# A change to a kernel

A Trainium2 kernel in raw Bass. Each change is traced through the code before it is run; then its result is given, and at the end why.

## The inputs

From the reference program:

~~~python
D_MODEL = 1024
BATCH = 1
SEQ = 1024
DEPTH = 1
DEC_BATCH = 8
DEC_SEQ = 4
PAST_LEN = 512
PAGE_SIZE = 128
NSA_HEADS = 8
NSA_KV_HEADS = 2
NSA_GROUP = NSA_HEADS // NSA_KV_HEADS
NSA_HEAD_DIM = 64
NSA_WIDTH = NSA_HEADS * NSA_HEAD_DIM
NSA_KV_WIDTH = NSA_KV_HEADS * NSA_HEAD_DIM
CMP_BLOCK = 32
CMP_STRIDE = 16
CMP_HIDDEN = 2 * NSA_HEAD_DIM
SEL_BLOCK = 64
SEL_TOPN = 16
WINDOW = 512
GLA_HEADS = 4
GLA_KEY_WIDTH = D_MODEL // 2
GLA_VAL_WIDTH = D_MODEL
GLA_DK = GLA_KEY_WIDTH // GLA_HEADS
GLA_DV = GLA_VAL_WIDTH // GLA_HEADS
GLA_GATE_RANK = 16
GLA_GATE_TAU = 16.0
GLA_CHUNK = 32
Q_BLOCK = 128
NORM_EPS = 1e-6
NEG_INF = -1e30
TINY = 1e-30
FORCE_BONUS = 1e4
IN_SIZES = (NSA_WIDTH, 6 * NSA_KV_WIDTH, 3 * NSA_HEADS, NSA_WIDTH, GLA_KEY_WIDTH, GLA_KEY_WIDTH, GLA_VAL_WIDTH, GLA_GATE_RANK, GLA_VAL_WIDTH, 2 * D_MODEL)
D_IN = NSA_WIDTH * 2 + 6 * NSA_KV_WIDTH + 3 * NSA_HEADS + 2 * GLA_KEY_WIDTH + 2 * GLA_VAL_WIDTH + GLA_GATE_RANK + 2 * D_MODEL
~~~

The reference program's inputs, by name, type and shape:

~~~text
x_prompt: float32 [1, 1024, 1024]
x_sample: float32 [8, 4, 1024]
cache_k_cmp: float32 [1, 40, 128, 2, 64]
cache_v_cmp: float32 [1, 40, 128, 2, 64]
cache_k_slc: float32 [1, 40, 128, 2, 64]
cache_v_slc: float32 [1, 40, 128, 2, 64]
cache_k_win: float32 [1, 8, 512, 2, 64]
cache_v_win: float32 [1, 8, 512, 2, 64]
state_gla: float32 [1, 8, 4, 128, 256]
page_table: int32 [8, 4]
norm_g: float32 [1, 1024]
w_in: float32 [1, 1024, 6952]
phi_k_pe: float32 [1, 32, 64]
phi_k_w1: float32 [1, 2048, 128]
phi_k_w2: float32 [1, 128, 64]
phi_v_pe: float32 [1, 32, 64]
phi_v_w1: float32 [1, 2048, 128]
phi_v_w2: float32 [1, 128, 64]
gla_alpha_up: float32 [1, 16, 512]
gla_alpha_b: float32 [1, 512]
gla_norm_g: float32 [1, 256]
w_branch_a: float32 [1, 512, 1024]
w_branch_b: float32 [1, 1024, 1024]
w_out: float32 [1, 1024, 1024]
final_norm_g: float32 [1024]
~~~

## The kernel

This version passes the check below. Parts that the changes do not touch are left out, as marked.

~~~python
from contextlib import ExitStack
import concourse.bass as bass
from concourse import mybir
F32 = mybir.dt.float32
FR = mybir.dt.float32r
I32 = mybir.dt.int32
ALU = mybir.AluOpType
ACT = mybir.ActivationFunctionType
AX = mybir.AxisListType.X
P = 128
D = 1024
KT = D // P
SEQ = 1024
PT = SEQ // P
DB, DS = 8, 4
ST = DB * DS
TILES = PT + 1
TOK = SEQ + ST
NF = TOK // 3
PAST, PAGE, NPAGES, NPOOL = 512, 128, 4, 40
H, G, R, HD = 8, 2, 4, 64
CB, CS = 32, 16
NCP = (SEQ - CB) // CS + 1
NCS = (PAST + DS - CB) // CS + 1
WIN = 512
GH, DK, DV = 4, 128, 256
RANK, TAU = 16, 16.0
CH = 32
EPS, BIG, TINY = 1e-6, 1e30, 1e-30
# ... lines 30 to 34 left out
def slope_of(r, g):
    return 2.0 ** -(R * g + r + 1)
def hybrid_step(nc, a, outs):
# ... lines 38 to 47 left out
    def sem(name):
        if name not in sem_names:
            sem_names[name] = spare.pop() if spare else ctx.enter_context(
                nc.semaphore(name if stage == 0 else f"{name}_{stage}"))
        return sem_names[name]
# ... lines 53 to 59 left out
    def at(name, shape, offset, dt=F32):
        return nc.alloc_sbuf_tensor_at(name, shape, dt, offset=SB0 + offset)
# ... lines 62 to 68 left out
    with ctx:
        ps = ctx.enter_context(nc.psum_tensor("ps", [P, 8, 512], F32))
        ident = at("ident", [P, P], 0)
# ... lines 72 to 80 left out
        RING = HH + 67584
# ... lines 82 to 84 left out
        REST = RING + 28672
# ... lines 86 to 88 left out
        NP = 44
# ... lines 90 to 106 left out
        NK = PAST + ST
# ... lines 108 to 123 left out
        tiles = [Tile("key", j, w_cols(w_in, C_KV + P * c)) for j, c in enumerate((0, 1, 2, 4, 3, 5))]
# ... lines 125 to 140 left out
        class Ring:
# ... lines 142 to 147 left out
            def start(self, eng, c):
                t = self.tiles[c]
                view = self.raw[:, c % self.nraw, 0:t.kt * t.m].rearrange("p (k c) -> p k c", c=t.m)
                for rows, col, n, src in t.parts:
                    eng.dma_start(view[rows, :, col:col + n], src).then_inc(sem(f"{self.of}w_loaded{c % self.nraw}"), 16)
# ... lines 153 to 163 left out
            def low(self, dve, c):
# ... lines 165 to 184 left out
        qT = at("qT", [P, R, TOK], REST)
        kT = at("kT", [P, 2, TOK], REST + 16896)
        vtok = at("vtok", [P, TILES, 256], REST + 25344)
# ... lines 188 to 210 left out
        w1 = at("w1", [P, 16, P], REST + 43008)
# ... lines 212 to 218 left out
        def w1_high(act, kv):
            act.wait_ge(sem("w1_loaded"), 16 * (kv + 1))
            for j in range(2):
                nc.scalar.activation(w1H[j][:, :, :], w1[:, 8 * j:8 * j + 8, :], ACT.Copy).then_inc(sem("w1_high"), 1)
        def bias_rows(dve, link, kv):
# ... lines 224 to 226 left out
            for s in range(16):
                col = pe2[:, kv, s:s + 1]
# ... lines 229 to 240 left out
        NU = 3 * NP
        unit = {"pe": 0, "act": 0, "dve": 0, "sp": 0}
# ... lines 243 to 254 left out
        def units(name, count):
            first = unit[name]
            unit[name] = min(NU, first + count)
            return range(first, unit[name])
        def pe_units(pe, count=1):
            for u in units("pe", count):
                c, n, t, bank = unit_of(u)
                if n == 0:
                    pe.wait_ge(sem("w_low"), c + 1)
                if u >= 2:
                    unit_out(pe, u - 2)
                ring.products(c, n, bank, hH, hL).then_inc(sem("u_done"), 1)
        def act_units(act, count=1):
            for u in units("act", count):
                c, n, t, bank = unit_of(u)
                act.wait_ge(sem("u_done"), u + 1)
                slot_stored(act, u)
                func = ACT.Sigmoid if t.kind in ("za", "zb", "ma", "mb") else ACT.Copy
                nc.scalar.activation(stg[:, u % NSTG, :], ps[:, bank, 0:NF], func,
                                     scale=DK ** -0.5 if t.kind == "gq" else 1.0).then_inc(sem("f_act"), 1)
                if n == 2 and c + 2 < NT:
                    ring.high(act, c + 2)
        def dve_units(dve, count=1):
            for u in units("dve", count):
                c, n, t, bank = unit_of(u)
                if t.kind in ("za", "zb"):
                    dve.wait_ge(sem("f_act"), u + 1)
                    z, x = stg[:, u % NSTG, :], ps[:, bank, 0:NF]
                    if t.kind == "za":
                        ins = nc.vector.tensor_tensor(z, x, z, ALU.mult)
                    else:
                        ins = nc.vector.scalar_tensor_tensor(out=z, in0=x, scalar=gn_col[:, t.i % 2:t.i % 2 + 1], in1=z,
                                                             op0=ALU.mult, op1=ALU.mult)
                    ins.then_inc(sem("f_dve"), 1)
                if n == 2 and c + 2 < NT:
                    ring.low(dve, c + 2)
        def sp_units(sp, count=1):
            for u in units("sp", count):
                c, n, t, bank = unit_of(u)
                if n == 0 and c + 3 < NT:
                    ring.load(sp, c + 3)
                unit_out(sp, u)
                sp.dma_start(p_spill[c - FIRST][:, NF * n:NF * n + NF], stg[:, u % NSTG, :])\
                    .then_inc(sem(f"p_stored{u % NSTG}"), 16)
# ... lines 299 to 306 left out
        def _(pe):
# ... lines 308 to 380 left out
        def _(pool):
            pool.memset(ssq, 1.0).then_inc(sem("consts"), 1)
            for m in (ident, tri):
                pool.memset(m[:, :], 0.0 if m is ident else 1.0).then_inc(sem("consts0"), 1)
# ... lines 385 to 400 left out
            for r in range(R):
                for g in range(G):
                    pool.memset(slope[:, G * r + g:G * r + g + 1], slope_of(r, g)).then_inc(sem("slopes"), 1)
# ... lines 404 to 419 left out
        def _(dve):
# ... lines 421 to 495 left out
        def _(act):
# ... lines 497 to 544 left out
            for c in range(FIRST):
                for t in keys_turned(c):
                    n = rows_of(t)
                    act.wait_ge(sem("tok_done"), t + 1)
                    nc.scalar.activation(vtok[0:n, t, :], ps[0:n, 7, 0:256], ACT.Copy).then_inc(sem("v_copied"), 1)
# ... lines 550 to 557 left out
                if t.kind == "q":
                    dst, scale = qT[:, t.i, :], qs_col[:, t.i:t.i + 1]
                else:
                    dst, scale = fm_tile(t.i), 1.0
                nc.scalar.activation(split3(dst), banks(c % 2, t.m), ACT.Copy, scale=scale).then_inc(sem("t_act"), 1)
# ... lines 563 to 572 left out
        def _(sp):
# ... lines 574 to 588 left out
            def store_tokens():
                for j, (pd, sd) in enumerate(((p_kc, s_kc), (p_vc, s_vc), (p_ks, s_ks), (p_kw, s_kw),
                                              (p_vs, s_vs), (p_vw, s_vw))):
                    src, col = (ktok, P * j) if j < 4 else (vtok, P * (j - 4))
# ... lines 593 to 632 left out
        def _(pe):
# ... lines 634 to 645 left out
            def hidden(st):
# ... lines 647 to 658 left out
                first = 0 if half == 0 else 4
# ... lines 660 to 709 left out
        def _(pool):
# ... lines 711 to 744 left out
        def _(dve):
# ... lines 746 to 804 left out
            for g in range(G):
                rows = slice(HD * g, HD * g + HD)
# ... lines 807 to 826 left out
            for g in range(G):
                rows = slice(HD * g, HD * g + NCP)
                c = slice(HD * g, HD * g + HD)
                nc.vector.tensor_copy(vc[rows, c], ps[rows, 1, c]).then_inc(sem("c2_copied"), 1)
# ... lines 831 to 834 left out
        def _(act):
# ... lines 836 to 851 left out
            def activations(st):
# ... lines 853 to 858 left out
                spans += [(ps[:, 0, P + 32 * NB * g:P + 32 * NB * g + 32 * NB].rearrange("p (b c) -> p b c", b=NB)
                           [:, :, 0:NCS], 128 + NS2 * g + NSH * half, NB) for g in range(G)]
                for src, c0, n in spans:
                    for i, func in enumerate((ACT.Identity, ACT.Sigmoid)):
                        dst = hid[:, i, c0:c0 + NCP] if n == 1 else \
                            hid[:, i, c0:c0 + NSH].rearrange("p (b c) -> p b c", b=NB)
                        nc.scalar.activation(dst, src, func, bias=cbias[:, kv:kv + 1]).then_inc(sem("hid_read"), 1)
# ... lines 866 to 869 left out
            act_units(act)
# ... lines 871 to 873 left out
            act_units(act)
            kX_high(1)
            activations(1)
            act_units(act)
            batches(2)
            w1_high(act, 1)
            act_units(act, 3)
            activations(2)
            batches(3)
            act_units(act)
# ... lines 884 to 886 left out
            act_units(act, 3)
        @block.sync
        def _(sp):
# ... lines 890 to 892 left out
            sp.dma_start(grow, gate_spill.rearrange("(q b) x t c -> (b x t) q c", q=2)).then_inc(sem("grow_loaded"), 16)
            sp_units(sp, 6)
            sp.wait_ge(sem("hid_done"), 2)
            load_w1(sp, 1)
            sp_units(sp, 12)
# ... lines 898 to 907 stand in the diff
        cdist = at("cdist", [P, 2, 512], REST + 96288)
        tmp = at("tmp", [P, 2, 512], REST + 96288)
# ... lines 910 to 920 stand in the diff
        ZU = [(0, 2), (1, 2)] + [(gp, br) for gp in range(2) for br in range(2)]
        PU = [(gp, br) for gp, br in ZU if br < 2]
        def fetch_pages(eng, n, which, dst):
            gp, br = PU[n]
# ... lines 925 to 928 left out
            for b in range(NB):
                B = NB * gp + b
                if br == 0:
                    ins = eng.indirect_dma_start(
                        dst[:, b, :], None, a[f"cache_{which}_slc"].rearrange("o n (s j) g d -> (o n s) (j g d)", j=4),
                        bass.IndirectOffsetOnAxis(ap=idx[:, B:B + 1], axis=0))
                else:
# ... lines 936 to 957 stand in the diff
        def _(pe):
            def cmp_scores(i):
                if i >= 2:
                    pe.wait_ge(sem("cmp_scored"), i - 1)
                for r in range(R):
                    mm = nc.tensor.matmul(ps[:, i % 2, P * r:P * r + P], qT[:, r, P * i:P * i + P],
                                          kc[:, r, :, :].rearrange("p g c -> p (g c)"), start=True, stop=True)
                mm.then_inc(sem("cmp_qk"), 1)
            def cmp_turn(i):
# ... lines 967 to 969 left out
                for r in range(R):
                    mm = nc.tensor.transpose(ps[:, 4 + i % 2, P * r:P * r + P], cP[:, i % 2, P * r:P * r + P],
                                             ident[:, :])
                mm.then_inc(sem("cmp_T"), 1)
            def cmp_values(i):
# ... lines 975 to 977 left out
                nc.tensor.matmul(ps[:, 6 + i % 2, :], vc[:, :], pPT[:, i % 2, 0, :], start=True, stop=True)\
# ... lines 979 to 981 left out
            pe_units(pe, 3)
            for i in range(PT + 1):
                if i < PT:
                    cmp_turn(i)
                if i + 2 < PT:
                    cmp_scores(i + 2)
# ... lines 988 to 1037 stand in the diff
                pe.wait_ge(sem("pT_act"), min(last_cut(4 * j + 3) + 2, ncut))
                for br in range(2):
                    for i in range(2):
                        col = P * (2 * br + i)
                        for g in range(G):
                            mm = nc.tensor.matmul(ps[HD * g:HD * g + HD, 4, col:col + P],
                                                  wcol[:, j % 2, g, br, i:i + 1].to_broadcast([P, HD]), ident[:, :],
# ... lines 1045 to 1061 stand in the diff
        def _(pool):
            link = linker(pool, "pool_link")
            for s in cleared:
                pool.sem_clear(s)
            nc.gpsimd.memset(aupR[:, :], 0.0).then_inc(sem("aup_zero"), 1)
            for i in range(PT):
# ... lines 1068 to 1073 left out
                nc.gpsimd.affine_select(out=v, in_=v, compare_op=ALU.is_ge, fill=BIG, base=P * i - (CB - 1),
# ... lines 1075 to 1078 left out
            bs, bw = dist[:, 0:SEQ], dist[:, SEQ:SEQ + P]
            link(nc.gpsimd.iota(bs, pattern=[[-1, SEQ]], base=SEQ - P, channel_multiplier=1,
                                allow_small_or_imprecise_dtypes=True))
            link(nc.gpsimd.affine_select(out=bw, in_=bs[:, SEQ - P - WIN:SEQ - WIN], compare_op=ALU.is_gt,
                                         fill=BIG, base=0, pattern=[[1, P]], channel_multiplier=-1))
            nc.gpsimd.affine_select(out=bs[:, SEQ - P:SEQ], in_=bs[:, SEQ - P:SEQ], compare_op=ALU.is_ge,
                                    fill=BIG, base=0, pattern=[[-1, P]], channel_multiplier=1)\
                .then_inc(sem("dist_ready"), 1)
            def add(j):
# ... lines 1088 to 1090 left out
                pool.wait_ge(sem("O_out"), j + 1)
                link(nc.gpsimd.tensor_tensor(t[:, 0:2 * P], t[:, 0:2 * P], t[:, 2 * P:4 * P], ALU.add))
                nc.gpsimd.tensor_tensor(o, o, t[:, 0:2 * P], ALU.add).then_inc(sem("o_added"), 1)
            pool.wait_ge(sem("cmp_out"), PT)
            for j in range(4 * R - 2):
                add(j)
            pool.wait_ge(sem("w_low"), NT)
            fetch_pages(pool, 0, "k", raw[:, :, :].rearrange("p n (b c) -> p (n b) c", c=512))
            add(4 * R - 2)
            pool.wait_ge(sem("u_done"), NU)
# ... lines 1101 to 1103 left out
        def _(dve):
# ... lines 1105 to 1108 left out
            def cmp_score(i):
# ... lines 1110 to 1114 left out
                nc.vector.tensor_tensor(t, ps[:, i % 2, :], cdist[:, i % 2, :], ALU.add).then_inc(sem("cmp_scored"), 1)
# ... lines 1116 to 1122 left out
            def cmp_weights(i):
# ... lines 1124 to 1131 left out
                link(nc.vector.tensor_reduce(l, v8(e), AX, ALU.add))
                link(nc.vector.tensor_scalar(l, l, TINY, None, ALU.max))
                link(nc.vector.reciprocal(l, l))
                link(nc.vector.tensor_tensor(rg(l), rg(l), gate[:, i, 0:8].rearrange("p (g r) -> p r g", g=G), ALU.mult))
                if i >= 2:
                    dve.wait_ge(sem("cmp_T"), i - 1)
# ... lines 1138 to 1140 left out
            cmp_weights(0)
            cmp_weights(1)
            dve_units(dve, 3)
            for i in range(PT):
                if i + 2 < PT:
# ... lines 1146 to 1176 stand in the diff
                    dve.wait_ge(sem("w_spread"), j - 1)
                dve.wait_ge(sem("probs"), 8 * j + 8)
                for g in range(G):
                    l, w = lcol[:, j % 2, g, :, :], wcol[:, j % 2, g, :, :]
                    link(nc.vector.tensor_scalar(w, l, TINY, None, ALU.max))
                    link(nc.vector.reciprocal(w, w))
                    ins = nc.vector.tensor_tensor(w, w, gate[:, 2 * ip:2 * ip + 2, 8 + R * g + r:24:8].rearrange(
                        "p i b -> p b i"), ALU.mult)
                    if g == 0:
                        link(ins)
                ins.then_inc(sem("w_ready"), 1)
            def drain(j):
                dve.wait_ge(sem("w_copied"), j + 1)
                dve.wait_ge(sem("av_done"), last_cut(4 * j + 3) + 1)
                nc.vector.tensor_tensor(tmp[:, j % 2, :], tmp[:, j % 2, :], ps[:, 6 + j % 2, :], ALU.mult)\
                    .then_inc(sem("O_out"), 1)
            def decode_queries():
                dve.wait_ge(sem("Qb_zero"), 1)
                for r in range(R):
                    for g in range(G):
                        rows = slice(HD * g, HD * g + HD)
                        c0 = DS * R * g + DS * r
                        nc.vector.tensor_scalar(Qb[rows, :, c0:c0 + DS],
                                                qT[rows, r, SEQ:TOK].rearrange("p (b t) -> p b t", t=DS),
# ... lines 1201 to 1217 stand in the diff
        @block.scalar
        def _(act):
            copy = lambda dst, src: nc.scalar.activation(dst, src, ACT.Copy)
            def cmp_exp(i):
                act.wait_ge(sem("cmp_sub"), i + 1)
                if i >= 2:
                    act.wait_ge(sem("cmp_probs"), i - 1)
                nc.scalar.activation(cE[:, i % 2, :], cD[:, i % 2, :], ACT.Exp, scale=-1.0).then_inc(sem("cmp_exp"), 1)
            def cmp_copy(i):
                act.wait_ge(sem("cmp_T"), i + 1)
                if i >= 2:
                    act.wait_ge(sem("cmp_av"), i - 1)
                copy(pPT[:, i % 2, 0, :], ps[:, 4 + i % 2, :]).then_inc(sem("cmp_pT"), 1)
# ... lines 1231 to 1236 left out
            act_units(act, 3)
            for i in range(PT):
# ... lines 1239 to 1242 left out
                    cmp_store(i - 1)
                act_units(act)
            cmp_store(PT - 1)
            act_units(act)
            act.wait_ge(sem("aup_loaded"), 48)
# ... lines 1248 to 1280 stand in the diff
        @block.sync
        def _(sp):
            sp.wait_ge(sem("aup_zero"), 1)
# ... lines 1284 to 1290 stand in the diff
            sp.wait_ge(sem("o_added"), 4 * R)
        spare.extend(cleared)
        kp = [at("kp0", [P, 4, 512], RING), at("kp1", [P, 4, 512], HH)]
        kpT = at("kpT", [P, 2, NB, 512], HH + 24576)
        zbias = at("zbias", [P, 2, 2, NK], HH + 40960)
# ... lines 1296 to 1301 left out
        orow = at("orow", [P, 2, HD], 212064)
        w0, w1 = (zcol[:, c:c + 1] for c in (9, 10))
# ... lines 1304 to 1512 left out
        def gates_out(act, h):
# ... lines 1514 to 1518 left out
            if h < EARLY:
                for n in range(3):
                    act.wait_ge(sem("g_done"), 3 * h + n + 1)
                    nc.scalar.activation(zl[:, NF * n:NF * n + NF], ps[:, gate_bank(h, n), 0:NF], ACT.Identity,
                                         bias=ab_col[:, h:h + 1]).then_inc(sem("zl_part" if n < 2 else "zl_copied"), 1)
# ... lines 1524 to 1527 left out
        def log1p(act, h):
            act.wait_ge(sem("minus_abs"), h + 1)
            nc.scalar.activation(ls[:, :], ls[:, :], ACT.Exp).then_inc(sem("act_link"), 1)
            act.wait_ge(sem("act_link"), h + 1)
            nc.scalar.activation(ls[:, :], ls[:, :], ACT.Ln, bias=1.0).then_inc(sem("log1p_ready"), 1)
        def exps(act, h):
# ... lines 1534 to 1536 left out
            nc.scalar.activation(eb[:, :], bsum[:, :], ACT.Exp, scale=1.0 / TAU).then_inc(sem("from_act"), 1)
            nc.scalar.activation(e1[:, :], bsum[:, :], ACT.Exp, scale=-1.0 / TAU).then_inc(sem("from_act"), 1)
        def tail_exps(act, h):
            act.wait_ge(sem("to_act"), 2 * h + 2)
            nc.scalar.activation(ls[:, :], ls[:, :], ACT.Exp, scale=1.0 / TAU).then_inc(sem("from_act"), 1)
# ... lines 1542 to 1561 left out
        def _(pe):
# ... lines 1563 to 1575 left out
            def scores(u):
                gp, br = ZU[u]
                if br < 2:
                    u2 = PU.index(ZU[u])
                    pe.wait_ge(sem("kpT_copied"), NB * (u2 + 1))
                if u >= 1:
                    pe.wait_ge(sem("z_scored"), u)
                for b in range(NB):
                    rows = slice(32 * b, 32 * b + 32)
                    q = Qb[:, NB * gp + b, :]
                    if br == 2:
                        mm = nc.tensor.matmul(ps[rows, 0, 0:NCS], q, kcs[:, NB * gp + b, :], start=True, stop=True)
                    else:
                        nc.tensor.matmul(ps[rows, 0, 0:PAST], q, kpT[:, u2 % 2, b, :], start=True, stop=True)
                        mm = nc.tensor.matmul(ps[rows, 1, 0:ST], q, kT[:, br, SEQ:TOK], start=True, stop=True)
                mm.then_inc(sem("z_qk"), 1)
            def turn_probs(u):
# ... lines 1593 to 1597 left out
                if br == 2:
                    mm = nc.tensor.transpose(ps[0:NCS, 7, 0:P], zP[:, u % 2, 0:NCS], ident[:, :])
                else:
                    for j in range(4):
                        nc.tensor.transpose(ps[:, 7, P * j:P * j + P], zP[:, u % 2, P * j:P * j + P], ident[:, :])
                    mm = nc.tensor.transpose(ps[0:ST, 6, 2 * P:3 * P], zP[:, u % 2, PAST:NK], ident[:, :])
                mm.then_inc(sem("zPT_done"), 1)
            def values(u):
                gp, br = ZU[u]
                pe.wait_ge(sem("zPT_copied"), u + 1)
                if br == 2:
                    for b in range(NB):
                        rows = slice(32 * b, 32 * b + 32)
                        mm = nc.tensor.matmul(ps[rows, 6, 0:P], zPT[0:NCS, 0, rows], vcs[:, NB * gp + b, :],
                                              start=True, stop=True)
                else:
                    u2 = PU.index(ZU[u])
                    pe.wait_ge(sem(f"vp_loaded{u2 % 2}"), 16 * NB * (u2 // 2 + 1))
                    for j in range(5):
                        for b in range(NB):
                            rows = slice(32 * b, 32 * b + 32)
                            if j < 4:
                                mm = nc.tensor.matmul(ps[rows, 6, 0:P], zPT[:, j, rows],
                                                      vp[:, u2 % 2, b, P * j:P * j + P], start=(j == 0), stop=False)
                            else:
# ... lines 1623 to 1629 stand in the diff
            unit_out(pe, NU - 2)
            unit_out(pe, NU - 1)
            gates(pe, 0)
            pe.wait_ge(sem("O_out"), 4 * R)
            for u in range(len(ZU)):
# ... lines 1635 to 1637 left out
                if u + 1 < len(ZU):
                    scores(u + 1)
                values(u)
# ... lines 1641 to 1657 left out
        def _(pool):
# ... lines 1659 to 1663 left out
            link(nc.gpsimd.tensor_scalar(zx[:, :], zx[:, :], t_row, None, ALU.add))
            new = slice(PAST, NK)
# ... lines 1666 to 1687 left out
            link(nc.gpsimd.affine_select(out=tris[:, :].rearrange("p (b t) -> p b t", t=DS),
                                         in_=tris[:, :].rearrange("p (b t) -> p b t", t=DS), compare_op=ALU.is_ge,
                                         fill=0.0, base=0, pattern=[[-DS, DB], [0, DS]], channel_multiplier=1))
# ... lines 1691 to 1694 left out
            for n in range(2):
                pool.wait_ge(sem(f"p_stored{n}"), 16 * ((NU - n + NSTG - 1) // NSTG))
# ... lines 1697 to 1700 left out
        def _(dve):
            link = linker(dve, "dve_link")
            link(nc.vector.memset(orow[:, :, :], 0.0))
            def score(u):
                gp, br = ZU[u]
                nk = NCS if br == 2 else NK
                dve.wait_ge(sem("z_qk"), u + 1)
                if u >= 2:
                    dve.wait_ge(sem("z_probs"), u - 1)
                    dve.wait_ge(sem("z_bias"), u - 1)
                nc.vector.tensor_tensor_reduce(
                    zS[:, u % 2, 0:nk], ps[:, 0:2, :].rearrange("p a c -> p (a c)")[:, 0:nk],
                    zcb if br == 2 else zbias[:, gp, br, :], 1.0, 3e38, ALU.add, ALU.min, zmin[u % 2])\
                    .then_inc(sem("z_scored"), 1)
# ... lines 1715 to 1765 left out
            for n in range(NSTG):
                dve.wait_ge(sem(f"p_stored{n}"), 16 * ((NU - n + NSTG - 1) // NSTG))
# ... lines 1768 to 1772 left out
        def _(act):
            copy = lambda dst, src: nc.scalar.activation(dst, src, ACT.Copy)
            def probs(u):
                br = ZU[u][1]
                nk = NCS if br == 2 else NK
# ... lines 1778 to 1807 left out
        def _(sp):
            sp.dma_start(o_spill[:, R - 1, :], oTn[:, R - 1, :]).then_inc(sem("o_spilled"), 16)
            for n in range(NSTG):
                sp.wait_ge(sem(f"p_stored{n}"), 16 * ((NU - n + NSTG - 1) // NSTG))
# ... lines 1812 to 1820 left out
            for gp in range(2):
                sp.wait_ge(sem("z_out"), max(u for u, unit in enumerate(ZU) if unit[0] == gp) + 1)
# ... lines 1823 to 1825 left out
        def _(pe):
            def diagonal_products(h, t):
                i, bank, c0 = h % 2, t // 4, P * (t % 4)
                past = (Q0[i][:, t, :], Q1[i][:, t, :], qd[i][:, P * t + 3 * CH:P * t + P])
                for x in range(4):
                    rows = slice(CH * x, CH * x + CH)
# ... lines 1832 to 1835 left out
                for x in range(4):
                    rows = slice(CH * x, CH * x + CH)
# ... lines 1838 to 1841 left out
            def core(h):
                i = h % 2
                last = h + 1 == GH
# ... lines 1845 to 1916 left out
                for q in range(2):
                    for x in range(4):
                        rows = slice(32 * x, 32 * x + ST)
# ... lines 1920 to 2000 left out
        def _(pool):
# ... lines 2002 to 2023 left out
            for f in range(KT):
                pool.wait_ge(sem("mix_low"), f + 1)
                nc.gpsimd.tensor_copy(mixS[:, f, 0:ST], mixL[f][:, SEQ:TOK].bitcast(F32)).then_inc(sem("mixS_ready"), 1)
        @block.vector
        def _(dve):
# ... lines 2029 to 2053 left out
            def sample_states(h):
                dve.wait_ge(sem("su_done"), h + 1)
                for b in range(DB):
                    s = state_of(h)[:, b, :]
                    nc.vector.scalar_tensor_tensor(out=s, in0=s,
                                                   scalar=ebs[:, h % 2, DS * b + DS - 1:DS * b + DS],
                                                   in1=ps[:, (3, 4, 5, 7)[b % 4], DV * (b // 4):DV * (b // 4) + DV],
                                                   op0=ALU.mult, op1=ALU.add).then_inc(sem("sS_ready"), 1)
# ... lines 2062 to 2169 left out
            for f in range(KT):
# ... lines 2171 to 2176 left out
                nc.vector.tensor_tensor(x, x, ta[f][:, :], ALU.add).then_inc(sem("mixed"), 1)
# ... lines 2178 to 2187 left out
            def y_add(n):
# ... lines 2189 to 2193 left out
                if order[n] == PT:
                    dve.wait_ge(sem("y_moved"), 1)
                    link(nc.vector.tensor_tensor(y, ps[0:m, b:b + 2, :].rearrange("p a c -> p (a c)"), x, ALU.add))
                    nc.vector.tensor_tensor(y, y, ysum[:, :], ALU.add).then_inc(sem("y_added"), 1)
# ... lines 2198 to 2204 left out
                nc.vector.tensor_tensor(y[:, 0:512], ps[:, b, :], x[:, 0:512], ALU.add).then_inc(sem("y_added"), 1)
# ... lines 2206 to 2209 left out
                nc.vector.tensor_tensor(y[:, 512:D], ps[:, b + 1, :], x[:, 512:D], ALU.add).then_inc(sem("y_added"), 1)
            def y_finish(n):
                m = rows_of(order[n])
                ss, r = fst[0:m, 2 * n:2 * n + 1], fst[0:m, 2 * n + 1:2 * n + 2]
                if n < TILES - 1:
                    dve.wait_ge(sem("y_squared"), n + 1)
                    nc.vector.tensor_scalar(r, ss, 1.0 / D, EPS, ALU.mult, ALU.add).then_inc(sem("y_var"), 1)
                else:
                    dve.wait_ge(sem("y_squared"), n + 2)
                    dve.wait_ge(sem("half_var"), 1)
                    nc.vector.scalar_tensor_tensor(out=r, in0=ss, scalar=1.0 / D, in1=fst[:, 20:21], op0=ALU.mult,
                                                   op1=ALU.add).then_inc(sem("y_var"), 1)
# ... lines 2222 to 2232 left out
        def _(act):
# ... lines 2234 to 2351 left out
        def _(sp):
# ... lines 2353 to 2357 left out
            for h in range(GH):
# ... lines 2359 to 2374 left out
                if h + 2 == GH:
                    sp.wait_ge(sem("elem_done"), GH)
                    for r in range(R):
                        sp.dma_start(oF[:, r, 0:SEQ], o_spill[:, r, :]).then_inc(sem(f"oF_loaded{r}"), 16)
# ... lines 2379 to 2473 left out
~~~

## The check

Each version is built for the chip and then run in the instruction-level simulator with its race detector on. The run must end, and the outputs must be finite and agree with the reference within bounds. A version can fail by a data race, a semaphore race, a deadlock, NaN or inf, wrong values, a read of memory that it has not written, or a refusal by the build. The simulator fills memory that was never written with NaN and refuses most reads of bytes that still belong to an earlier tile.

## Change 1, to the kernel above

~~~diff
--- before.py
+++ after.py
@@ -898,10 +898,10 @@
             sp.wait_ge(sem("grow_loaded"), 16)
         joined.close()
         cleared = retire()
-        NSP = 3
+        NBLK = 24
         NPT = 2
         oTn = at("oTn", [P, R, SEQ], REST + 34560)
-        sP = at("sP", [P, NSP, G, SEQ], REST + 50944)
+        sP = at("sP", [P, G, NBLK * P], REST + 50944)
         dist = at("dist", [P, SEQ + P], REST + 75520)
         stat = at("stat", [P, 96], REST + 80128)
         Qb = at("Qb", [P, DB, 32], REST + 80512)
@@ -910,11 +910,11 @@
         pPT = at("pPT", [P, NPT, G, 512], REST + 100384)
         aupR = at("aupR", [P, GH * DK], RING + 8192)
         aupS = at("aupS", [P, GH * DK], REST + 81600, FR)
-        cbuf = sP[:, :, :, :].rearrange("p n g c -> p (n g c)")[:, 0:4096].rearrange("p (k n c) -> p k n c", k=4, n=2)
+        cbuf = sP[:, :, :].rearrange("p g c -> p (g c)")[:, 0:4096].rearrange("p (k n c) -> p k n c", k=4, n=2)
         cS, cD, cE, cP = (cbuf[:, k, :, :] for k in range(4))
         mcmp = (stat[:, 0:8], stat[:, 8:16])
         lcmp = (stat[:, 16:24], stat[:, 24:32])
-        mcol = stat[:, 32:40]
+        mcol = stat[:, 32:48]
         lcol = stat[:, 48:64].rearrange("p (n g b i) -> p n g b i", n=2, g=G, b=2)
         wcol = stat[:, 64:80].rearrange("p (n g b i) -> p n g b i", n=2, g=G, b=2)
         vp = at("vp", [P, 2, 4, 512], HH + 8192)
@@ -936,22 +936,46 @@
                     ins = eng.dma_start(dst[:, b, :], a[f"cache_{which}_win"][0, B].rearrange("(p j) g d -> p (j g d)", j=4))
                 ins.then_inc(sem(f"{which}p_loaded{n % 2}"), 16)
         U = [(r, i, br) for r in range(R) for i in range(PT) for br in range(2)]
-        cuts, ncut = [], 0
-        for r, i, br in U:
-            if i < 4:
-                row = [(0, i + 1)]
-            else:
-                row = [(0, 4), (4, i - 3)] if br == 0 else [(0, 1), (1, 4)]
-            cuts.append([(ncut + j, c, w) for j, (c, w) in enumerate(row)])
-            ncut += len(row)
-        ahead = [(n, m, c, w) for n in range(len(U)) for m, c, w in cuts[n]]
+        blocks_of = [i + 1 if br == 0 else min(i + 1, 5) for r, i, br in U]
+        spot = [9, 0, 1, 22, 19, 16, 0, 4, 19, 14, 0, 19, 12, 0, 8, 0, 23, 5, 6, 8, 20, 0, 3, 7, 19, 0, 5, 19, 0, 7, 0, 19,
+                0, 1, 2, 4, 17, 21, 0, 4, 19, 0, 17, 5, 10, 19, 0, 19, 8, 0, 1, 9, 11, 21, 17, 0, 14, 6, 0, 19, 6, 0, 16, 0]
+        cuts, cut_of, fill = [[]], {}, 0
+        for n in range(len(U)):
+            c = 0
+            while c < blocks_of[n]:
+                if fill == 4:
+                    cuts.append([])
+                    fill = 0
+                w = min(blocks_of[n] - c, 4 - fill)
+                cuts[-1].append((n, c, w, fill))
+                for k in range(w):
+                    cut_of[n, c + k] = len(cuts) - 1
+                fill, c = fill + w, c + w
+        ncut = len(cuts)
+        parts, parts_to, last_part = [], [], {}
+        for m in range(ncut):
+            for n, c, w, f in cuts[m]:
+                edge = U[n][2] == 1 and blocks_of[n] == 5 and c == 0 and w > 1
+                for c1, w1, f1 in [(c, 1, f), (c + 1, w - 1, f + 1)] if edge else [(c, w, f)]:
+                    last_part[n] = len(parts)
+                    parts.append((n, m, c1, w1, f1))
+            parts_to.append(len(parts))
+        holder, free_at = [None] * NBLK, {}
+        for n in range(len(U)):
+            for k in range(blocks_of[n]):
+                free_at[n, k] = -1 if holder[spot[n] + k] is None else cut_of[holder[spot[n] + k]]
+            for k in range(blocks_of[n]):
+                holder[spot[n] + k] = (n, k)
+        UA = NU - 39
         LA = 3
         def last_cut(n):
-            return cuts[n][-1][0]
-        def closes(n):
-            return n >= 0 and n % 4 == 3
+            return cut_of[n, blocks_of[n] - 1]
+        def closed(m):
+            return [j for j in range(4 * R) if last_cut(4 * j + 3) == m]
         def spread_before(m):
             return sum(last_cut(4 * j + 3) + 1 < m for j in range(4 * R))
+        def units_at(m):
+            return UA * (m + 1) // ncut - UA * m // ncut
         joined = ExitStack()
         block = joined.enter_context(nc.Block())
         @block.tensor
@@ -988,50 +1012,56 @@
                 if i >= 1:
                     cmp_values(i - 1)
                 pe_units(pe)
-            def scores(n, m, c, w):
+            def first_key(n):
                 r, i, br = U[n]
-                k0 = 0 if br == 0 else max(0, i - WIN // P)
+                return 0 if br == 0 else max(0, i - WIN // P)
+            def scores(m):
                 if m == 0:
                     pe.wait_ge(sem("cmp_scored"), PT)
                 else:
-                    pe.wait_ge(sem("scored"), 2 * m)
-                for g in range(G):
-                    rows = slice(HD * g, HD * g + HD)
-                    mm = nc.tensor.matmul(ps[:, g, 0:P * w], qT[rows, r, P * i:P * i + P],
-                                          kT[rows, br, P * (k0 + c):P * (k0 + c + w)], start=True, stop=True)
+                    pe.wait_ge(sem("scored"), 2 * parts_to[m - 1])
+                for n, c, w, f in cuts[m]:
+                    r, i, br = U[n]
+                    k0 = first_key(n) + c
+                    for g in range(G):
+                        rows = slice(HD * g, HD * g + HD)
+                        mm = nc.tensor.matmul(ps[:, g, P * f:P * (f + w)], qT[rows, r, P * i:P * i + P],
+                                              kT[rows, br, P * k0:P * (k0 + w)], start=True, stop=True)
                 mm.then_inc(sem("qk_done"), 1)
-            def transposes(n, m, c, w):
+            def transposes(m):
                 if m == 0:
                     pe.wait_ge(sem("cmp_pT"), PT)
                 for g in range(G):
-                    pe.wait_ge(sem("probs"), 2 * n + g + 1)
+                    pe.wait_ge(sem("probs"), 2 * cuts[m][-1][0] + g + 1)
                     if m >= 1:
                         pe.wait_ge(sem(("pT_act", "pT_dve")[g]), m)
-                    if g == 0 and n >= 4:
+                    if g == 0 and spread_before(m):
                         pe.wait_ge(sem("w_copied"), spread_before(m))
-                    for k in range(w):
-                        mm = nc.tensor.transpose(ps[:, 4 + g, P * k:P * k + P],
-                                                 sP[:, n % NSP, g, P * (c + k):P * (c + k) + P], ident[:, :])
+                    for n, c, w, f in cuts[m]:
+                        for k in range(w):
+                            b = spot[n] + c + k
+                            mm = nc.tensor.transpose(ps[:, 4 + g, P * (f + k):P * (f + k) + P],
+                                                     sP[:, g, P * b:P * b + P], ident[:, :])
                     mm.then_inc(sem("pT_ready"), 1)
-            def values(n, m, c, w):
-                r, i, br = U[n]
-                k0 = 0 if br == 0 else max(0, i - WIN // P)
-                j = n // 4
-                col = P * (2 * br + i % 2)
+            def values(m):
                 if m == 0:
                     pe.wait_ge(sem("cmp_out"), PT)
-                if n % 4 == 0 and c == 0 and j >= 2:
-                    pe.wait_ge(sem("O_out"), j - 1)
                 pe.wait_ge(sem("pT_act"), m + 1)
                 pe.wait_ge(sem("pT_dve"), m + 1)
-                for k in range(w):
-                    first = c + k == 0
-                    last = m == last_cut(n) and k == w - 1
-                    for g in range(G):
-                        mm = nc.tensor.matmul(
-                            ps[HD * g:HD * g + HD, 6 + j % 2, col:col + P],
-                            vtok[:, k0 + c + k, P * br + HD * g:P * br + HD * g + HD],
-                            pPT[:, m % NPT, g, P * k:P * k + P], start=first, stop=last)
+                for n, c, w, f in cuts[m]:
+                    r, i, br = U[n]
+                    j = n // 4
+                    col = P * (2 * br + i % 2)
+                    if n % 4 == 0 and c == 0 and j >= 2:
+                        pe.wait_ge(sem("O_out"), j - 1)
+                    for k in range(w):
+                        key = first_key(n) + c + k
+                        for g in range(G):
+                            mm = nc.tensor.matmul(
+                                ps[HD * g:HD * g + HD, 6 + j % 2, col:col + P],
+                                vtok[:, key, P * br + HD * g:P * br + HD * g + HD],
+                                pPT[:, m % NPT, g, P * (f + k):P * (f + k) + P],
+                                start=c + k == 0, stop=c + k == blocks_of[n] - 1)
                 mm.then_inc(sem("av_done"), 1)
             def spread(j):
                 pe.wait_ge(sem("w_ready"), j + 1)
@@ -1045,17 +1075,17 @@
                                                   start=True, stop=True)
                 mm.then_inc(sem("w_spread"), 1)
             for m in range(LA):
-                scores(*ahead[m])
-            for n, m, c, w in ahead:
-                pe_units(pe)
-                transposes(n, m, c, w)
+                scores(m)
+            for m in range(ncut):
+                pe_units(pe, units_at(m))
+                transposes(m)
                 if m >= 1:
-                    values(*ahead[m - 1])
+                    values(m - 1)
                 if m + LA < ncut:
-                    scores(*ahead[m + LA])
-                if c == 0 and closes(n - 1):
-                    spread((n - 1) // 4)
-            values(*ahead[-1])
+                    scores(m + LA)
+                for j in closed(m - 1):
+                    spread(j)
+            values(ncut - 1)
             spread(4 * R - 1)
             pe_units(pe, NU)
         @block.gpsimd
@@ -1146,31 +1176,37 @@
                     cmp_score(i + 2)
                     cmp_weights(i + 2)
                 dve_units(dve)
-            def score(n, m, c, w):
-                r, i, br = U[n]
-                if n == 0:
-                    dve.wait_ge(sem("cmp_T"), PT)
-                    dve.wait_ge(sem("dist_ready"), 1)
-                if n >= NSP and c == 0:
-                    dve.wait_ge(sem("pT_ready"), 2 * (last_cut(n - NSP) + 1))
-                nk = cuts[n][-1][1] + cuts[n][-1][2]
-                dve.wait_ge(sem("qk_done"), m + 1)
-                b0 = SEQ if br == 1 and nk == 5 and c == 0 else SEQ - P * (nk - c)
-                for g in range(G):
-                    low = mcol[:, 2 * (n % 4) + g:2 * (n % 4) + g + 1]
-                    if c > 0:
-                        dve.wait_ge(sem("scored"), 2 * m + g - 1)
-                    nc.vector.tensor_tensor_reduce(
-                        sP[:, n % NSP, g, P * c:P * (c + w)], ps[:, g, 0:P * w],
-                        dist[:, b0:b0 + P * w], slope_of(r, g), 3e38 if c == 0 else low, ALU.add, ALU.min, low)\
-                        .then_inc(sem("scored"), 1)
-            def copies(n, m, c, w):
+            def score(m):
+                for p in range(parts_to[m - 1] if m else 0, parts_to[m]):
+                    n, _, c, w, f = parts[p]
+                    r, i, br = U[n]
+                    if p == 0:
+                        dve.wait_ge(sem("cmp_T"), PT)
+                        dve.wait_ge(sem("dist_ready"), 1)
+                    free = max(free_at[n, c + k] for k in range(w))
+                    if free >= 0:
+                        dve.wait_ge(sem("pT_ready"), 2 * (free + 1))
+                    if n >= 8 and c == 0:
+                        dve.wait_ge(sem("probs"), 2 * (n - 8) + 2)
+                    nk = blocks_of[n]
+                    dve.wait_ge(sem("qk_done"), m + 1)
+                    b0 = SEQ if br == 1 and nk == 5 and c == 0 else SEQ - P * (nk - c)
+                    for g in range(G):
+                        low = mcol[:, 2 * (n % 8) + g:2 * (n % 8) + g + 1]
+                        if c > 0:
+                            dve.wait_ge(sem("scored"), 2 * p + g - 1)
+                        nc.vector.tensor_tensor_reduce(
+                            sP[:, g, P * (spot[n] + c):P * (spot[n] + c + w)], ps[:, g, P * f:P * (f + w)],
+                            dist[:, b0:b0 + P * w], slope_of(r, g), 3e38 if c == 0 else low, ALU.add, ALU.min, low)\
+                            .then_inc(sem("scored"), 1)
+            def copies(m):
                 dve.wait_ge(sem("pT_ready"), 2 * m + 2)
                 if m >= NPT:
                     dve.wait_ge(sem("av_done"), m - NPT + 1)
+                w = cuts[m][-1][2] + cuts[m][-1][3]
                 nc.vector.tensor_copy(pPT[:, m % NPT, 1, 0:P * w], ps[:, 5, 0:P * w]).then_inc(sem("pT_dve"), 1)
-                if c == 0 and closes(n - 1):
-                    drain((n - 1) // 4)
+                for j in closed(m - 1):
+                    drain(j)
             def weigh(j):
                 r, ip = divmod(j, 4)
                 if j >= 2:
@@ -1201,17 +1237,19 @@
                                                 slope_of(r, g), None, ALU.mult).then_inc(sem("Qb_ready"), 1)
             dve_units(dve)
             for m in range(LA):
-                score(*ahead[m])
-            for n, m, c, w in ahead:
+                score(m)
+            for m in range(ncut):
+                dve_units(dve, units_at(m) - 1)
                 if m + LA < ncut:
-                    score(*ahead[m + LA])
-                if m == 12:
+                    score(m + LA)
+                if m == 9:
                     decode_queries()
                     dve.wait_ge(sem("aup_high"), 1)
                     nc.vector.tensor_tensor(aupS[0:64, :], aupR[0:64, :], aupS[0:64, :].bitcast(F32), ALU.subtract)
-                if c == 0 and closes(n):
-                    weigh(n // 4)
-                copies(n, m, c, w)
+                for j in range(4 * R):
+                    if cut_of[4 * j + 3, 0] == m:
+                        weigh(j)
+                copies(m)
                 dve_units(dve)
             drain(4 * R - 1)
             dve_units(dve, NU)
@@ -1248,33 +1286,35 @@
             copy(aupS[:, :], aupR[:, :]).then_inc(sem("aup_high"), 1)
             def probs(n):
                 r, i, br = U[n]
-                w = P * (cuts[n][-1][1] + cuts[n][-1][2])
+                w = P * blocks_of[n]
                 j = n // 4
                 if n % 4 == 0 and j >= 2:
                     act.wait_ge(sem("w_ready"), j - 1)
-                act.wait_ge(sem("scored"), 2 * (last_cut(n) + 1))
+                act.wait_ge(sem("scored"), 2 * (last_part[n] + 1))
                 for g in range(G):
-                    p = sP[:, n % NSP, g, 0:w]
-                    nc.scalar.activation(p, p, ACT.Exp, bias=mcol[:, 2 * (n % 4) + g:2 * (n % 4) + g + 1], scale=-1.0,
+                    p = sP[:, g, P * spot[n]:P * spot[n] + w]
+                    nc.scalar.activation(p, p, ACT.Exp, bias=mcol[:, 2 * (n % 8) + g:2 * (n % 8) + g + 1], scale=-1.0,
                                          accum_out=lcol[:, j % 2, g, br, i % 2:i % 2 + 1]).then_inc(sem("probs"), 1)
-            def copies(n, m, c, w):
+            def copies(m):
                 act.wait_ge(sem("pT_ready"), 2 * m + 1)
                 if m >= NPT:
                     act.wait_ge(sem("av_done"), m - NPT + 1)
+                w = cuts[m][-1][2] + cuts[m][-1][3]
                 copy(pPT[:, m % NPT, 0, 0:P * w], ps[:, 4, 0:P * w]).then_inc(sem("pT_act"), 1)
-                if c == 0 and closes(n - 1):
-                    spread((n - 1) // 4)
+                for j in closed(m - 1):
+                    spread(j)
             def spread(j):
                 act.wait_ge(sem("w_spread"), j + 1)
                 if j >= 2:
                     act.wait_ge(sem("o_added"), j - 1)
                 copy(tmp[:, j % 2, :], ps[:, 4, :]).then_inc(sem("w_copied"), 1)
             rows = 0
-            for n, m, c, w in ahead:
-                while rows < len(U) and last_cut(rows) <= m + LA - 2:
+            for m in range(ncut):
+                while rows < len(U) and (last_cut(rows) <= m + LA - 2 or cut_of[rows, 0] <= m):
                     probs(rows)
                     rows += 1
-                copies(n, m, c, w)
+                act_units(act, units_at(m) - 1)
+                copies(m)
                 act_units(act)
             spread(4 * R - 1)
             act_units(act, NU)
@@ -1284,7 +1324,7 @@
             for r0 in (0, 64, 96):
                 sp.dma_start(aupR[r0:r0 + RANK, :], a["gla_alpha_up"][0]).then_inc(sem("aup_loaded"), 16)
             for r in range(R - 1):
-                sp_units(sp, 43 + 24 * (r + 1) - unit["sp"])
+                sp_units(sp, 39 + UA * (last_cut(16 * r + 15) + 5) // ncut - unit["sp"])
                 sp.wait_ge(sem("o_added"), 4 * r + 4)
                 sp.dma_start(o_spill[:, r, :], oTn[:, r, :]).then_inc(sem("o_spilled"), 16)
             sp_units(sp, NU)
@@ -1623,7 +1663,7 @@
                                 mm = nc.tensor.matmul(ps[rows, 6, 0:P], zPT[0:ST, 4, rows],
                                                       vtok[0:ST, PT, P * br:P * br + P], start=False, stop=True)
                 mm.then_inc(sem("z_av"), 1)
-            pe.wait_ge(sem("scored"), 2 * ncut)
+            pe.wait_ge(sem("scored"), 2 * len(parts))
             scores(0)
             pe.wait_ge(sem("w_copied"), 4 * R)
             turn_pages(2)
~~~

### Trace

**1. Diff, hunk by hunk.**
- `sP` goes from `[P, 3, G, SEQ]` to `[P, G, 24*P]`. `cbuf` is re-viewed on it. `mcol` grows from `stat` 32:40 to 32:48.
- `cuts` is now packed four blocks to a cut. New names are `blocks_of`, `spot`, `cut_of`, `parts`, `parts_to`, `last_part`, `free_at`, `UA` and `units_at`.
- PE: `scores`, `transposes` and `values` work per cut (banks 0/1, 4/5, 6/7). The loop runs 66 cuts and calls `pe_units(units_at(m))`.
- DVE: `score` works per part with waits on `pT_ready`, `probs` and `scored`; `copies`, `weigh` and `drain` are re-triggered; `decode_queries` moves to m == 9.
- ACT: `probs`, `copies` and the unit split. SP: new unit counts. Later PE block: `scored` up to `2*len(parts)`.

**2. Layout.** Old `sP` was 3·2·1024·4 = 24576 B; the new one is 2·3072·4 = 24576 B, ending at REST+75520 where `dist` starts. `cbuf` takes 4096 of 6144 flat columns, the same bytes as before. Could a score overwrite live `cP`? Part 0 waits `cmp_T >= PT`, so all eight compressed transposes have read it. `mcol` 32:48 meets `lcol` at 48. Any user of `stat` 40:48 would be in omitted lines; none is printed.

**3. Packing.** Blocks per head r are 1,1,2,2,3,3,4,4,5,5,6,5,7,5,8,5 = 66. Four heads give 264 blocks, `ncut` = 66, every cut full. A block's cut is its index // 4. Copies use `[2] + [3]` of the last entry, which is w + fill = 4, a 512-column bank. An 8-block row spans at most three cuts (1+4+3).

**4. Distance masks.** With br = 1 and five blocks, block 0 needs `dist[SEQ:SEQ+P]`, only P wide. `edge` splits c = 0 with w > 1 into widths 1 and w−1; with w = 1 no split is needed. Later parts use SEQ−P(5−c). Row 8 (br 0) uses SEQ−P(5−c), ending on the diagonal. Key indices start at `first_key`, as in the old code.

**5. Slots: is anything overwritten early, or waited for too late?** In DVE trip m, `score(m+3)` comes before `copies(m)`, and PE's `transposes(m+1)` needs `pT_dve >= m+1`. So every `free_at` must be at most its own cut − 3. By hand:
- Head 0: row 6 (blocks 0-3, cut 3) frees cut 0. Row 8 at 19-23 (cuts 5,5,5,5,6) frees at most cut 2. Row 13 at 0-4 (cuts 12-13) frees 7-8. Row 14 at 8-15 frees up to cut 11, at cut 15. Row 15 at 0-4 (15,15,15,16,16) frees 12,12,12,12,13: exactly the margin.
- Head 1: row 22 at 3-6 (19,19,20,20) frees 16,16,16,17. Row 23 at 7 and 8 (20) frees 17. Row 24 at 20 (21) frees 18. Row 30 at 0-7 (29, 30×4, 31×3) frees 26, 27×4, 28×3.
- Head 2: row 35 (34) frees 31 at most. Row 37 (35) frees 32. Row 38 (36) frees 33. Row 39 (37) frees 34. Row 41 (39,39,39,40,40) frees 36,36,36,36,37. Row 42 at 19-22 (41) frees 38. Row 47 (48,48,48,49,49) frees 45,45,45,45,46.
- Head 3: row 53 (51,52,52) frees 48,49,49. Row 55 at 1 (53) frees 50. Row 56 at 17,18 (55) frees 52. Row 58 (57×4) frees 53,53,54,54. Row 63 (64,65…) frees 61,61,62.

The remaining rows have at least this margin. The largest end is 16 + 8 = 24 = `NBLK`. Each wait `pT_ready >= 2*(free+1)` covers both g. That transpose waited for `probs` of the cut's last row, so the ACT in-place exp is also before the overwrite.

**6. Running minimum.** Part p, group g waits `scored >= 2*p + g - 1`, the count reached by part p−1 with the same g. With c > 0, part p−1 is the same row. `low` at column `2*(n%8)+g` is reused after `probs >= 2*(n-8)+2`. Does that block? Seven intervening rows hold at least 16 blocks, so row n−8 ended at least four cuts earlier and ACT has it by trip m. ACT reads after `2*(last_part[n]+1)`. Closed.

**7. PE/ACT/DVE cycle.** `transposes(m)` needs every row touching cut m. ACT runs `probs` in trip m for rows with `cut_of[rows,0] <= m`, whose last cut is at most m+2. DVE scored cut m+2 in trip m−1, or in the prologue for m = 0. `scores(m+3)` waits `scored` through m+2, also done. `copies(m)` waits `av_done >= m-1`; `values(m-2)` ran in PE trip m−1. Last trip: `values(65)` after `copies(65)`. No cycle.

**8. Group hand-offs.** `probs(4j)` waits `w_ready >= j-1`. Now DVE may run a unit at the start of a trip that waits on `f_act`, while ACT's unit follows `probs`: can they lock? It would need `cut_of[4j-5,0]` equal to ACT's trip for row 4j. The tightest cases are row 15 at cut 15 against trip 17 for row 20, 31 against 34, and 48 against 50. They never meet. `weigh(j)` at `cut_of[4j+3,0]` needs `probs` that ACT issues by that trip. PE `spread(j)` at trip last_cut+1 waits `pT_act` for that trip's copy, so bank 4 is free; `transposes` waits `w_copied` whenever last_cut+1 < m. Groups end at least one cut apart, and j = 15 is handled after the loop with min(67, 66).

**9. PSUM accumulation.** In `values`, `start` is at block 0 and `stop` at the last block; rows run one after another, so no second group is open in the same bank and quadrants. The Trainium skill's PSUM page says a first matmul clears bits over its bank and written quadrants, not data, so finished columns survive. A row split between cuts resumes in its own bank, since other work uses banks 0, 1, 4, 5 and the units. `O_out >= j-1` at block 0 orders the drain of j−2; its trip is last_cut+1, at most the cut of row 4j because the middle group has at least six blocks. The scores are separate start/stop column ranges, the DVE waits for the whole cut's `qk_done`, and PE's next `scores` waits for `scored`, so neither score bank is read while written.

**10. Units.** UA = 132 − 39 = 93; `units_at` is 1 or 2, so `units_at(m) - 1` is never negative, and the sum is 93. The earlier start count is in omitted lines, but old SP's 43 + 24(r+1) fits 39 plus slack. With units a and a+1 in PE trip m, unit a+1 needs unit a−1 out; ACT and DVE finished a−1 at the end of trip m−1. ACT's early unit needs PE's units, issued before `transposes(m)`. `w_low` for unit 3c comes from unit 3c−4.

SP: row 15 ends in cut 16, so SP has 39 + 93·21//66 = 68 units before it waits on `o_added` 4, while ACT needs 39 + 93·18//66 = 64 through trip 17. Later pairs are 91 against 86 and 115 against 110. Stores and ring loads stay ahead.

**11. The rest.** `decode_queries` at m = 9 waits `Qb_zero` and `aup_high`; ACT issues the latter before its loop, and the `Qb_zero` producer is in omitted lines. Pool completes adds 0 to 13 before `w_low >= NT`, so ACT's last `spread` has `o_added >= 14`. `2*len(parts)` equals DVE's increments, so banks 0 and 1 are free for the decode scores. In the changed lines an instruction has at most one PSUM input, and PSUM operands have at most 512 columns.

**12. Weighing.** No fault is found. The riskiest new access is `score` writing blocks from the hand-made `spot` table, where several rows sit at the exact three-cut margin. `dve.wait_ge(sem("pT_ready"), 2 * (free + 1))` closes its race, and the table in step 5 closes its deadlock. What remains is hidden users of `stat` 40:48 and of the old names. The forecast is a pass.

Verdict before the run: it passes the check (chance of passing: 88 in 100).

### Result

The version passed the check. It also gave the right result on a Trainium2 chip.

## Why change 1 passed

A near version deadlocked:

~~~text
DeadlockException: Deadlock detected!
simulate(): machine quiescent with 17 timeline(s) still parked — deadlock:
  core 0 I-10706: parked on SemWait { wait: SyncWait { sync_type: semaphore, id: 198, ant_name: Some("f_dve_1"), wait_mode: sem_ge_imm, wait_value: Some(10), wait_reg: None }, receive_overhead_ns: 0 }
  core 0 I-4514: parked on SemWait { wait: SyncWait { sync_type: semaphore, id: 189, ant_name: Some("probs_1"), wait_mode: sem_ge_imm, wait_value: Some(29), wait_reg: None }, receive_overhead_ns: 12 }
[cut]
~~~

From that version to this one:

~~~diff
--- before.py
+++ after.py
@@ -1311,5 +1311,5 @@
             rows = 0
             for m in range(ncut):
-                while rows < len(U) and last_cut(rows) <= m + LA - 2:
+                while rows < len(U) and (last_cut(rows) <= m + LA - 2 or cut_of[rows, 0] <= m):
                     probs(rows)
                     rows += 1
~~~

The schedule could most easily break where a row of scores spans three cuts. The code's rule is that `transposes(m)` waits `2 * cuts[m][-1][0] + g + 1` on `probs`, so ACT must have issued the exp of every row that starts in cut m before its own `copies(m)`.

Row 14 has eight blocks, indices 53 to 60, in cuts 13, 14 and 15. The near version admits it only when `last_cut(rows) <= m + LA - 2`, that is 15 <= m+1, so in trip 14. In trip 13 ACT goes on to `copies(13)` and waits on `pT_ready`. PE must first run `transposes(13)`, which waits for `probs` 2·14+0+1 = 29. The message shows exactly that wait, `probs_1` at 29. The wait on `f_dve_1` at 10 is likely a unit behind the same stall.

The added `or cut_of[rows, 0] <= m` admits row 14 in trip 13. Its last cut is then m+2, which DVE scored in trip 12 by `score(m + LA)`, so `act.wait_ge(sem("scored"), 2 * (last_part[n] + 1))` can be met. Row 14 is the first row to span three cuts. The run on the chip also gave the right result.

The trace in hindsight. Step 7 decided it: it states that `transposes(m)` needs every row touching the cut and that the new condition reaches last cut m+2, already scored. The slot table of step 5, the unit counts of step 10 (68/64, 91/86, 115/110) and 264 blocks in 66 cuts recount correctly. Step 12 ranked the `spot` table as riskiest, while the near version broke at the `probs` condition that step 7 closed; step 7 did not point out that the first half of the condition alone fails at row 14. Steps 2, 10 and 11 leaned on left-out lines for `stat` 40:48, the starting unit count and `Qb_zero`; the pass settles those for this version.

To carry over. When rows are packed into fixed-width cuts, take the first row that spans the most cuts and check that the engine producing it is admitted by the row's first cut, and that the look-ahead has already scored its last cut.
